# A change to a kernel

A Trainium2 kernel in Tile. Each change is traced through the code before it is run; then its result is given, and at the end why.

## The inputs

From the reference program:

~~~python
D_MODEL = 1024
BATCH = 1
SEQ = 256
DEPTH = 2
MIX_WIDTH = D_MODEL
ATTN_WIDTH = MIX_WIDTH // 2
POOL_WIDTH = MIX_WIDTH - ATTN_WIDTH
HEAD_DIM = 64
N_HEADS = ATTN_WIDTH // HEAD_DIM
N_KV_HEADS = 2
GROUP = N_HEADS // N_KV_HEADS
KV_WIDTH = N_KV_HEADS * HEAD_DIM
WINDOW = 128
BLOCK = 128
ROT_DIM = HEAD_DIM // 4
ROPE_THETA = 500000.0
POOL_WINDOWS = (2, 4, 8, 16)
N_POOL_GROUPS = len(POOL_WINDOWS)
POOL_GROUP_WIDTH = POOL_WIDTH // N_POOL_GROUPS
IN_WIDTH = ATTN_WIDTH + 2 * KV_WIDTH + POOL_WIDTH
D_FF = ((int(np.ceil(8 * D_MODEL / 3)) + 255) // 256) * 256
N_MOD = 6
EPS = 1e-6
NEG_INF = -1e30
MLA_HEADS = 4
MLA_NOPE = 128
MLA_ROPE = 64
MLA_V = 128
MLA_Q_RANK = 384
MLA_KV_RANK = 256
MLA_ROPE_BASE = 10000.0
Q_BLOCK = 128
GLA_HEADS = 4
GLA_DK = 32
GLA_DV = 64
GLA_GATE_RANK = 16
GLA_GATE_NORM = 16.0
GLA_CHUNK = 64
RET_HEADS = 4
RET_DK = 32
RET_DV = 64
RET_CHUNK = 64
RET_ROPE_BASE = 10000.0
D_IN = sum(IN_SIZES)
D_FF_2 = 2816
CONV_W = 3
def setup_inputs(seed=0):
    out = dict(first_inputs(seed))
    for name, value in second_inputs(seed + 1).items():
        if name != "x":
            out[name + "_2"] = value
    return out
def setup_inputs(seed=0):
    import zlib
    import numpy as np
    out = dict(_drawn_inputs(seed))
    spreads = {}
    factors = {'g_pre_mix': 3.156,
     'g_pre_ffn': 2.994,
     'mla_q_norm_2': 8.0,
     'mla_kv_norm_2': 4.106,
     'mla_out_norm_2': 4.298,
     'gla_b_gate_2': 8.0,
     'gla_out_norm_2': 8.0,
     'ret_out_norm_2': 8.0,
     'ffn_norm_2': 4.291,
     'ffn_conv_b_2': 6.21,
     'final_norm_2': 2.802}
    for name, (base, spread) in spreads.items():
        noise = np.random.default_rng([zlib.crc32(name.encode()), seed]).standard_normal(out[name].shape)
        drawn = base * np.exp(spread * noise) if base else spread * noise
        out[name] = __import__('jax').numpy.asarray(drawn.astype(out[name].dtype))
    for name, factor in factors.items():
        out[name] = (out[name] * factor).astype(out[name].dtype)
    return out
~~~

## The kernel

This version passes the check below. Parts that the changes do not touch are left out, as marked.

~~~python
from contextlib import ExitStack
import numpy as np
import concourse.bass as bass
import concourse.tile as tile
from concourse import mybir
from concourse._compat import with_exitstack
F32 = mybir.dt.float32
F32R = mybir.dt.float32r
BF16 = mybir.dt.bfloat16
I32 = mybir.dt.int32
AF = mybir.ActivationFunctionType
ALU = mybir.AluOpType
DBG = None
P = 128
D = 1024
KD = 8
DFF = 2816
NC = DFF // P
# ... lines 19 to 28 stand in the diff
    out["ident"] = np.eye(P, dtype=np.float32)
    bands = np.zeros((3, 4, P, P), np.float64)
    for g, w in enumerate((2, 4, 8, 16)):
        for t in range(2):
# ... lines 33 to 42 left out
    out["invf"] = np.tile(inv.astype(np.float32), (P, 2))
# ... lines 44 to 63 left out
    lm = np.zeros((P, 8, P), np.int32)
    for n, s in enumerate(LEVELS):
        upper = (i & s) != 0
        start = (i // s) * s
        end = start + s
        r = i[:, None]
        tm[:, n] = np.where(
            upper[None], (r >= start[None]) & (r <= i[None]), (r > i[None]) & (r < end[None])
# ... lines 72 to 82 stand in the diff
    nc = tc.nc
    act, dve, pool_e, pe, sp = nc.scalar, nc.vector, nc.gpsimd, nc.tensor, nc.sync
    cpool = ctx.enter_context(tc.tile_pool(name="cpool", bufs=1))
    wraw = ctx.enter_context(tc.tile_pool(name="wraw", bufs=RAW_BUFS))
    wsp = ctx.enter_context(tc.tile_pool(name="wsp", bufs=HI_BUFS))
    work = ctx.enter_context(tc.tile_pool(name="work", bufs=2))
    accp = ctx.enter_context(tc.tile_pool(name="accp", bufs=4, space=bass.MemoryType.PSUM))
    psp = ctx.enter_context(tc.tile_pool(name="psp", bufs=4, space=bass.MemoryType.PSUM))
    def acc_tile():
        return accp.tile([P, 512], F32, tag="acc", name="acc")
    def ps_tile():
        return psp.tile([P, 512], F32, tag="ps", name="ps")
    def stt(out, in0, scalar, in1, op0, op1):
        dve.scalar_tensor_tensor(out=out, in0=in0, scalar=scalar, in1=in1, op0=op0, op1=op1)
    def tt(out, in0, in1, op, eng=None):
        (eng or dve).tensor_tensor(out=out, in0=in0, in1=in1, op=op)
    def copy_act(out, in_, scale=1.0):
        act.activation(out=out, in_=in_, func=AF.Copy, scale=scale)
    def hi_lo(hi, lo, src):
        copy_act(hi, src)
        tt(lo, src, hi.bitcast(F32), ALU.subtract)
    def bcast(ap1d, n):
        return ap1d.rearrange("(o n) -> o n", o=1).to_broadcast([P, n])
    def dbg(name, ap):
        if DBG is not None:
            d = nc.dram_tensor("dbg_" + name, ap.shape, F32, kind="ExternalOutput").ap()
            DBG["dbg_" + name] = 1
            sp.dma_start(out=d, in_=ap)
    ident = cpool.tile([P, P], F32, name="ident")
    sp.dma_start(out=ident, in_=I["ident"])
    x_res = [cpool.tile([P, D], F32, name=f"x{t}") for t in range(2)]
    rows = cpool.tile([20, P], F32, name="rows")
    sp.dma_start(out=rows[0:8], in_=I["c"].rearrange("o (k p) -> (o k) p", p=P))
    sp.dma_start(out=rows[8:16], in_=I["pool_scale"].rearrange("l (k p) -> (l k) p", p=P))
    posi = cpool.tile([2, P], I32, name="posi")
    sp.dma_start(out=posi, in_=I["positions"].rearrange("o (t p) -> (o t) p", p=P))
    for t in range(2):
        sp.dma_start(out=x_res[t], in_=I["x"][0, t * P:(t + 1) * P, :])
    mhalf = cpool.tile([P, 8], F32, name="mhalf")
    pool_e.memset(mhalf, -0.5)
    ones_f = cpool.tile([P, P], F32, name="ones_f")
    pool_e.memset(ones_f, 1.0)
    ones = cpool.tile([P, P], F32R, name="ones")
    pool_e.tensor_copy(ones, ones_f)
    NH = NC // 2
# ... lines 128 to 133 left out
    xT_hi = cpool.tile([P, 2, KD, P], F32R, name="xT_hi")
    xT_lo = cpool.tile([P, 2, KD, P], F32R, name="xT_lo")
    def arena():
        parts = [cpool.tile([P, NH * 256], F32, tag=f"big{n}", name="arena") for n in range(4)]
        used = [0] * 4
        def take(*shape):
            n = int(np.prod(shape))
            w = next(i for i in range(4) if used[i] + n <= NH * 256)
            v = parts[w][:, used[w]:used[w] + n]
            used[w] += n
            if len(shape) == 2:
                v = v.rearrange("p (a b) -> p a b", b=shape[1])
            elif len(shape) == 3:
                v = v.rearrange("p (a b c) -> p a b c", b=shape[1], c=shape[2])
            return v
        return take
    def load_raw(src, a, n):
        raw = wraw.tile([P, CH], F32, tag="raw", name="raw")
        r = raw[:, :a * n].rearrange("p (a n) -> p a n", n=n)
        sp.dma_start(out=r, in_=src)
        return raw, r
    def load_split(src, a, n):
        raw, _ = load_raw(src, a, n)
        hi = wsp.tile([P, CH], F32R, tag="whi", name="whi")
        lo = wsp.tile([P, CH], F32R, tag="wlo", name="wlo")
# ... lines 159 to 162 left out
        pe.matmul(ps, lhsT=xh, rhs=wh, start=first, stop=False)
        pe.matmul(ps, lhsT=xh, rhs=wl, start=False, stop=False)
        pe.matmul(ps, lhsT=xl, rhs=wh, start=False, stop=last)
    def token_product(chunks, operand, done, rate=0):
        ps = {}
        held = {}
        n = len(chunks)
        for step in range(n + LAG):
            for t, j in ((0, step), (1, step - LAG)):
                if not 0 <= j < n:
                    continue
                src, a, width, items = chunks[j]
                if t == 0:
                    fill(int((j + 1) * rate) - int(j * rate))
                    held[j] = load_split(src, a, width)
                wh, wl = held[j]
                for idx, c0, c1, kt, key, first, last in items:
                    if first:
                        ps[t, key] = acc_tile()
                    xh, xl = operand(t, kt)
                    mm3(ps[t, key][:, :c1 - c0], xh, xl, wh[:, idx, c0:c1], wl[:, idx, c0:c1], first, last)
                    if last:
                        done(t, key, ps[t, key])
                if t == 1:
                    held.pop(j)
    def row_chunks(w, order):
        order = list(order)
        out_chunks = []
        for j, k in enumerate(order):
            items = [(0, half * 512, half * 512 + 512, k, half, j == 0, j == len(order) - 1) for half in range(2)]
            out_chunks.append((w[k * P:(k + 1) * P, :].rearrange("(k p) n -> p k n", p=P), 1, D, items))
        return out_chunks
    def col_chunks(w, blocks):
        out_chunks = []
        for key, c0, c1 in blocks:
            n = c1 - c0
            per = 4 if n <= 256 else 2
            for k0 in range(0, KD, per):
                src = w[k0 * P:(k0 + per) * P, c0:c1].rearrange("(k p) n -> p k n", p=P)
# ... lines 202 to 205 left out
    def fill(n):
        for _ in range(min(n, len(filler))):
            filler.pop(0)()
    x_operand = lambda t, kt: (xT_hi[:, t, kt, :], xT_lo[:, t, kt, :])
    def g_operand(g):
        return lambda t, kt: tuple(a[:, t * P:(t + 1) * P] for a in g_at(g, kt))
    def square_sum(src, n, acc):
        sq = work.tile([P, 512], BF16, tag="sq", name="sq", bufs=1)
        act.activation(out=sq[:, :n], in_=src, func=AF.Square, accum_out=acc)
# ... lines 215 to 227 stand in the diff
    def head_rstd(sq, heads, d):
        ss = work.tile([P, 8], F32, tag="hss", name="hss")
        dve.tensor_reduce(out=ss[:, :heads], in_=sq, axis=mybir.AxisListType.X, op=ALU.add)
        dve.tensor_scalar(out=ss[:, :heads], in0=ss[:, :heads], scalar1=1.0 / d, scalar2=EPS,
# ... lines 232 to 235 left out
    def to_xT(t, k0, src):
        ps = ps_tile()
        n = src.shape[-1] // P
        for k in range(n):
            pe.transpose(ps[:, k * P:(k + 1) * P], src[:, k * P:(k + 1) * P], ident)
        v = ps[:, :n * P].rearrange("p (k q) -> p k q", q=P)
# ... lines 242 to 255 stand in the diff
    act.activation(out=colT[:, :8], in_=ps[:, :8], func=AF.Silu)
    dve.tensor_copy(colT[:, 8:16], ps[:, 8:16])
# ... lines 258 to 282 stand in the diff
                              scalar2=None, op0=ALU.mult)
        magic = 1.5 * 2.0 ** 23
        dve.tensor_scalar(out=n, in0=ang, scalar1=float(1 / (2 * np.pi)), scalar2=magic, op0=ALU.mult, op1=ALU.add)
        dve.tensor_scalar(out=n, in0=n, scalar1=magic, scalar2=None, op0=ALU.subtract)
# ... lines 287 to 300 left out
        tt(c, c, m, ALU.add)
        dve.tensor_scalar(out=c, in0=c, scalar1=pi, scalar2=-pi, op0=ALU.min, op1=ALU.max)
        v = lambda a: a.rearrange("p (t f) -> p t f", t=2)
        act.activation(out=sn[:, :, 8:16], in_=v(ang), func=AF.Sin)
# ... lines 305 to 368 stand in the diff
        b = scr[:, heads:2 * heads, :]
        tt(a, dst[:, :, 0:16], cs[:, t:t + 1, :].to_broadcast(shape), ALU.mult)
        half = [P, heads, 8]
# ... lines 372 to 391 stand in the diff
            dbg(f"hT1_{l}_{t}", xT_hi[:, t].bitcast(F32))
        take = arena()
        prob1, probT1, prob0, probT0 = take(8, 256), take(2, 8, P), take(8, P), take(1, 8, P)
# ... lines 395 to 426 left out
        def on_q(t, ps):
# ... lines 428 to 481 left out
            def values():
                p4 = ps_tile()
                for h in range(8):
                    e = h // 4
                    for kb in range(nk):
                        pe.matmul(p4[64 * (h % 2):64 * (h % 2) + 64, (h // 2) * P:(h // 2) * P + P],
                                  lhsT=vz[kb if t else 0][:, 64 * e:64 * e + 64], rhs=probT[t][:, kb, h, :],
                                  start=kb == 0, stop=kb == nk - 1)
                hi_lo(xT_hi[:, t, 0:4, :], xT_lo[:, t, 0:4, :], p4.rearrange("p (k q) -> p k q", q=P))
# ... lines 491 to 496 left out
                      x_operand, on_proj, 2.4 if l == 0 else 1)
        for t in range(2):
            dbg(f"mT1_{l}_{t}", xT_hi[:, t].bitcast(F32))
# ... lines 500 to 534 stand in the diff
            cols = slice(c * P, c * P + P)
            ws = [load_split(w[:, cols].rearrange("(k p) n -> p k n", p=P), KD, P) for w in (wa, wb)]
            ps = acc_tile()
            for half, (wh, wl) in enumerate(ws):
                o = ps[:, half * 256:half * 256 + 256]
                for k in range(KD):
                    pe.matmul(o, lhsT=wh[:, k, :], rhs=xT_hi[:, :, k, :], start=k == 0, stop=False)
                    pe.matmul(o, lhsT=wh[:, k, :], rhs=xT_lo[:, :, k, :], start=False, stop=False)
# ... lines 543 to 632 stand in the diff
        def on_cq(t, ps):
            qnT, qrT = qnT_[t], qrT_[t]
            norm_cols(ps[:, :384], 384, qn, cz)
# ... lines 636 to 643 left out
                              start=k == 0, stop=k == 2)
            copy_act(qnT.rearrange("p k q -> p (k q)"), p3)
            p4 = ps_tile()
# ... lines 647 to 653 stand in the diff
            ct = rope_t[:, 0:1, tok].to_broadcast([P, 2, P])
            sn_ = rope_t[:, 1:2, tok].to_broadcast([P, 2, P])
            tt(qrT, pv[:, 0], ct, ALU.mult)
            tt(rt, pv[:, 1], sn_, ALU.mult)
            tt(qrT, qrT, rt, ALU.add)
        def on_ckv(t, ps):
# ... lines 660 to 680 left out
            p4 = ps_tile()
            for k in range(2):
                pe.matmul(p4, lhsT=ckT[:, k, :], rhs=ukh[:, k, :, 128:256], start=k == 0, stop=k == 1)
            dve.tensor_copy(vv[t], p4)
# ... lines 685 to 690 stand in the diff
            mx = work.tile([P, 4], F32, tag="mmx", name="mmx")
            sm = work.tile([P, 4], F32, tag="msm", name="msm")
            rd = work.tile([P, 4], F32, tag="mrd", name="mrd")
# ... lines 694 to 703 left out
            for b in range(2):
# ... lines 705 to 708 left out
                for n in range(2):
                    m = 2 * b + n
                    act.activation(out=mp[:, m, :w], in_=sv[:, n, :], func=AF.Exp, bias=mx[:, m:m + 1], scale=sc,
                                   accum_out=sm[:, m:m + 1])
# ... lines 713 to 725 left out
            hv = lambda a: a.rearrange("p (h d) -> p h d", h=4)
            up = lambda a: a.rearrange("p (h o) -> p h o", o=1).to_broadcast([P, 4, P])
# ... lines 728 to 732 left out
            r = head_rstd(hv(sq), 4, 128)
            tt(hv(o), hv(o), up(r), ALU.mult)
            tt(o, o, mon, ALU.mult)
# ... lines 736 to 742 stand in the diff
                pe.transpose(p2[:, n * P:n * P + P], gz[:, n * P:n * P + P], ident)
            copy_act(gT[:, 0, :], p2[:, 0:P], 32.0 ** -0.5)
# ... lines 745 to 751 stand in the diff
            pe.transpose(p2[0:16, 0:P], lrz, ident)
            pool_e.memset(lrT[0:17, :], 1.0)
            dve.tensor_copy(lrT[0:16, :], p2[0:16, 0:P])
# ... lines 755 to 757 left out
            act.activation(out=la[:, 0], in_=gk, func=AF.Abs)
            act.activation(out=la[:, 1], in_=la[:, 0], func=AF.Exp, scale=-1.0)
            act.activation(out=la[:, 1], in_=la[:, 1], func=AF.Ln, bias=1.0)
# ... lines 761 to 810 stand in the diff
            for h in range(4):
                c = slice(64 * h, 64 * h + 64)
                q = slice(h * P, h * P + P)
                if t:
                    pe.matmul(o[:, c], lhsT=sX[:, q], rhs=v[0][:, c], start=True, stop=False)
                pe.matmul(o[:, c], lhsT=sA[:, q], rhs=v[t][:, c], start=t == 0, stop=True)
        def on_rqkv(t, ps):
# ... lines 818 to 831 left out
            for kb in range(1 + t):
                for h in range(4):
                    rows_ = slice(32 * h, 32 * h + 32)
                    pe.matmul(p3[h][:, kb * P:kb * P + P], lhsT=rT[t - kb][rows_, 1, :], rhs=rT[t][rows_, 0, :],
                              start=True, stop=True)
# ... lines 837 to 868 stand in the diff
                    nxt(t)
            return done
# ... lines 871 to 901 stand in the diff
        'gla_b_gate_2', 'gla_out_norm_2', 'ret_out_norm_2', 'w_out_2', 'ffn_norm_2', 'ffn_w_up_2', 'ffn_conv_w_2',
        'ffn_conv_b_2', 'ffn_w_down_2', 'final_norm_2']
def kernel(**inputs):
# ... lines 905 to 908 left out
    values = {name: np.ascontiguousarray(inputs[name]) for name in _INS}
# ... lines 910 to 918 left out
~~~

## The check

Each version is built for the chip and then run in the instruction-level simulator with its race detector on. The run must end, and the outputs must be finite and agree with the reference within bounds. A version can fail by a data race, a semaphore race, a deadlock, NaN or inf, wrong values, a read of memory that it has not written, or a refusal by the build. The simulator fills memory that was never written with NaN and refuses most reads of bytes that still belong to an earlier tile. Tile gives a tile its slot at its first write; tiles of one tag take their slots in the order in which the code first writes them, while other ready work may be reordered; a deadlock over slots is found when the kernel is built.

## Change 1, to the kernel above

~~~diff
--- before.py
+++ after.py
@@ -19,10 +19,11 @@
 EPS = 1e-6
 NEG = -1e30
 LEVELS = (64, 32, 16, 8, 4, 2, 1)
-RAW_BUFS = 5
+RAW_BUFS = 4
 HI_BUFS = 5
 CH = 1024
 LAG = 3
+ON_PE = {(0, 1)}
 def _const_arrays():
     i = np.arange(P)
     out = {}
@@ -72,11 +73,11 @@
         )
         x = i[:, None] ^ i[None, :]
         lm[:, n] = (x >= s) & (x < 2 * s) & (diff > 0)
-    lm[:, 7] = np.eye(P)
     tm[:, 7] = i[:, None] > i[None]
     tm[:, 8] = i[:, None] <= i[None]
     out["tmat"] = (tm / 16.0).astype(np.float32)
-    out["lmask"] = lm
+    up = np.stack([(i & s_) != 0 for s_ in LEVELS])
+    out["lmask"] = np.ascontiguousarray(np.stack([lm[:, n, up[n]] for n in range(7)], 1))
     return out
 @with_exitstack
 def two_blocks_kernel(ctx: ExitStack, tc: tile.TileContext, I: dict, out: bass.AP):
@@ -215,13 +216,12 @@
     def rstd_of(parts, n, tag="rs"):
         ss = work.tile([P, 2], F32, tag=tag + "s", name="ss")
         for h, src in enumerate(parts):
-            square_sum(src, src.shape[-1], ss[:, h:h + 1])
+            sq = work.tile([P, 512], BF16, tag="sq", name="sq", bufs=1)
+            act.activation(out=sq[:, :src.shape[-1]], in_=src, func=AF.Square, scale=float(n ** -0.5),
+                           accum_out=ss[:, h:h + 1])
         ve = work.tile([P, 1], F32, tag=tag + "v", name="ve")
-        if len(parts) == 2:
-            tt(ve, ss[:, 0:1], ss[:, 1:2], ALU.add)
-            dve.tensor_scalar(out=ve, in0=ve, scalar1=1.0 / n, scalar2=EPS, op0=ALU.mult, op1=ALU.add)
-        else:
-            dve.tensor_scalar(out=ve, in0=ss[:, 0:1], scalar1=1.0 / n, scalar2=EPS, op0=ALU.mult, op1=ALU.add)
+        more = dict(scalar2=ss[:, 1:2], op1=ALU.add) if len(parts) == 2 else dict(scalar2=None)
+        pool_e.tensor_scalar(out=ve, in0=ss[:, 0:1], scalar1=EPS, op0=ALU.add, **more)
         r = work.tile([P, 1], F32, tag=tag + "r", name="rs")
         tt(r, ve, mhalf[:, 0:1], ALU.pow, pool_e)
         return r
@@ -242,14 +242,26 @@
         hi_lo(xT_hi[:, t, k0:k0 + n, :], xT_lo[:, t, k0:k0 + n, :], v)
     def norm_in(t, gain, shift=None):
         x = x_res[t]
-        r = rstd_of([x[:, :512], x[:, 512:]], D)
+        xs = []
         for h in range(2):
             s = slice(h * 512, h * 512 + 512)
-            y = work.tile([P, 512], F32, tag="hn", name="hn")
-            stt(y, x[:, s], r, gain[:, s], ALU.mult, ALU.mult)
+            y = work.tile([P, 512], F32, tag="hn", name="hn", bufs=4)
+            tt(y, x[:, s], gain[:, s], ALU.mult)
+            xs.append(y)
+        r = rstd_of([x[:, :512], x[:, 512:]], D)
+        dg = work.tile([P, P], F32, tag="dg", name="dg")
+        dve.tensor_scalar(out=dg, in0=ident, scalar1=r, scalar2=None, op0=ALU.mult)
+        for h in range(2):
+            ps = ps_tile()
             if shift is not None:
-                tt(y, y, shift[:, s], ALU.add)
-            to_xT(t, 4 * h, y)
+                for k in range(4):
+                    pe.matmul(ps[:, k * P:k * P + P], lhsT=shift[0:1, (4 * h + k) * P:(4 * h + k + 1) * P],
+                              rhs=ones_f[0:1, :], start=k == 0, stop=False)
+            for k in range(4):
+                pe.matmul(ps[:, k * P:k * P + P], lhsT=xs[h][:, k * P:k * P + P], rhs=dg,
+                          start=shift is None and k == 0, stop=k == 3)
+            v = ps.rearrange("p (k q) -> p k q", q=P)
+            hi_lo(xT_hi[:, t, 4 * h:4 * h + 4, :], xT_lo[:, t, 4 * h:4 * h + 4, :], v)
     ps = ps_tile()
     pe.transpose(ps[:, :16], rows[:16, :], ident[:16, :16])
     colT = cpool.tile([P, 16], F32, name="colT")
@@ -258,25 +270,31 @@
     masks = cpool.tile([P, 256], BF16, name="masks")
     identb = cpool.tile([P, P], BF16, name="identb")
     dve.tensor_copy(identb, ident)
-    b1 = ExitStack()
-    b1p = b1.enter_context(tc.tile_pool(name="b1p", bufs=1))
-    mask_f = b1p.tile([P, 256], F32, name="mask_f")
-    sp.dma_start(out=mask_f, in_=I["masks"])
-    dve.tensor_copy(masks, mask_f)
-    bands = b1p.tile([P, 3, 4, P], F32, name="bands")
-    cs = b1p.tile([P, 2, 16], F32, name="cs")
-    sn = b1p.tile([P, 2, 16], F32, name="sn")
+    def slot(tag, n=D, dtype=F32, bufs=1):
+        return cpool.tile([P, n], dtype, tag=tag, name=tag, bufs=bufs)
+    def split3(v, b, c):
+        return v.rearrange("p (a b c) -> p a b c", b=b, c=c)
+    def split2(v, b):
+        return v.rearrange("p (a b) -> p a b", b=b)
+    tables = slot("s_tab", 1536)
+    bands = split3(tables, 4, P)
+    cs = cpool.tile([P, 2, 16], F32, name="cs")
+    sn = cpool.tile([P, 2, 16], F32, name="sn")
+    c_rep = slot("s_crep")
     def block1_tables():
         sp.dma_start(out=bands, in_=I["bands"])
-        invf = b1p.tile([P, 2, 8], F32, name="invf")
+        mask_f = slot("s_mhl", 1024)[:, :256]
+        sp.dma_start(out=mask_f, in_=I["masks"])
+        dve.tensor_copy(masks, mask_f)
+        invf = cpool.tile([P, 2, 8], F32, name="invf")
         sp.dma_start(out=invf, in_=I["invf"].rearrange("p (t f) -> p t f", t=2))
-        posf = b1p.tile([2, P], F32, name="posf")
+        posf = cpool.tile([2, P], F32, name="posf")
         dve.tensor_copy(posf, posi)
         ps = ps_tile()
         pe.transpose(ps[:, :2], posf, ident[:2, :2])
-        pos = b1p.tile([P, 2], F32, name="pos")
+        pos = cpool.tile([P, 2], F32, name="pos")
         dve.tensor_copy(pos, ps[:, :2])
-        W = b1p.tile([P, 6, 16], F32, name="ropew")
+        W = cpool.tile([P, 6, 16], F32, name="ropew")
         ang, n, nh, nl, c, m = (W[:, j] for j in range(6))
         for t in range(2):
             dve.tensor_scalar(out=ang[:, 8 * t:8 * t + 8], in0=invf[:, t], scalar1=pos[:, t:t + 1],
@@ -305,64 +323,69 @@
         act.activation(out=cs[:, :, 0:8], in_=v(c), func=AF.Sin)
         dve.tensor_scalar(out=sn[:, :, 0:8], in0=sn[:, :, 8:16], scalar1=-1.0, scalar2=None, op0=ALU.mult)
         dve.tensor_copy(cs[:, :, 8:16], cs[:, :, 0:8])
-    def modulation(l, s, finish):
-        box = []
-        steps = []
+    def modulation(l, s, finish, on_pe):
+        box = {}
         def begin():
-            acc = b1p.tile([P, D], F32, tag="macc", name="macc", bufs=2)
-            box.append(acc)
-            pool_e.memset(acc, 0.0)
-            sp.dma_start(out=acc[0:1, :], in_=I["ada_b"][l:l + 1, s * D:(s + 1) * D])
+            if on_pe:
+                box["ps"] = [acc_tile() for h in range(2)]
+                box["b"] = slot("s_mhl")
+                sp.dma_start(out=box["b"][0:1, :], in_=I["ada_b"][l:l + 1, s * D:(s + 1) * D])
+                for h in range(2):
+                    pe.matmul(box["ps"][h], lhsT=ones_f[0:1, :], rhs=box["b"][0:1, h * 512:h * 512 + 512],
+                              start=True, stop=False)
+            else:
+                box["acc"] = slot("s_acc")
+                pool_e.memset(box["acc"], 0.0)
+                sp.dma_start(out=box["acc"][0:1, :], in_=I["ada_b"][l:l + 1, s * D:(s + 1) * D])
         def mac(k):
             src = I["ada_w"][l, k * P:(k + 1) * P, s * D:(s + 1) * D]
             _, r = load_raw(src.rearrange("(k p) n -> p k n", p=P), 1, D)
-            stt(box[0], r[:, 0, :], colT[:, k:k + 1], box[0], ALU.mult, ALU.add)
+            if on_pe:
+                for h in range(2):
+                    pe.matmul(box["ps"][h], lhsT=c_rep[:, k * P:k * P + P], rhs=r[:, 0, h * 512:h * 512 + 512],
+                              start=False, stop=k == KD - 1)
+            else:
+                stt(box["acc"], r[:, 0, :], colT[:, k:k + 1], box["acc"], ALU.mult, ALU.add)
         def end():
-            hi = b1p.tile([P, D], F32R, tag="mhi", name="mhi")
-            lo = b1p.tile([P, D], F32R, tag="mlo", name="mlo")
-            hi_lo(hi, lo, box[0])
             for h in range(2):
                 c = slice(h * 512, h * 512 + 512)
+                if on_pe:
+                    finish(c, box["ps"][h])
+                    continue
+                both = slot("s_mhl", 1024, F32R)
+                hi, lo = both[:, :512], both[:, 512:]
+                hi_lo(hi, lo, box["acc"][:, c])
                 ps = ps_tile()
-                pe.matmul(ps, lhsT=ones, rhs=hi[:, c], start=True, stop=False)
-                pe.matmul(ps, lhsT=ones, rhs=lo[:, c], start=False, stop=True)
+                pe.matmul(ps, lhsT=ones, rhs=hi, start=True, stop=False)
+                pe.matmul(ps, lhsT=ones, rhs=lo, start=False, stop=True)
                 finish(c, ps)
-        for k in range(KD):
-            steps.append(lambda k=k: ((begin() if k == 0 else None), mac(k), (end() if k == KD - 1 else None)))
-        return steps
+        return [lambda k=k: ((begin() if k == 0 else None), mac(k), (end() if k == KD - 1 else None))
+                for k in range(KD)]
     mods = {}
     def mod_tile(l, s, tag):
         if (l, s) not in mods:
-            mods[l, s] = b1p.tile([P, D], F32, tag=tag, name=tag, bufs=2)
+            mods[l, s] = slot(tag, bufs=2)
         return mods[l, s]
-    def mod_shift(l, s):
-        return modulation(l, s, lambda c, ps: copy_act(mod_tile(l, s, "ada_s")[:, c], ps))
-    def mod_gain(l, s, g, tag, plus):
+    def mod_shift(l, s, on_pe):
+        return modulation(l, s, lambda c, ps: copy_act(mod_tile(l, s, "s_shift")[0:1, c], ps[0:1, :]), on_pe)
+    def mod_gain(l, s, g, tag, plus, on_pe):
         gb = []
         def finish(c, ps):
             if not gb:
-                gb.append(b1p.tile([P, D], F32, tag="gb", name="gb"))
+                gb.append(slot("s_gb"))
                 sp.dma_start(out=gb[0], in_=bcast(g[l], D))
             stt(mod_tile(l, s, tag)[:, c], ps, plus, gb[0][:, c], ALU.add, ALU.mult)
-        return modulation(l, s, finish)
+        return modulation(l, s, finish, on_pe)
     def mod_steps(l, s):
+        on_pe = (l, s) in ON_PE
         if s in (0, 3):
-            return mod_shift(l, s)
-        g, tag, plus = {1: ("g_pre_mix", "ada_a", 1.0), 4: ("g_pre_ffn", "ada_a", 1.0),
-                        2: ("g_post_mix", "ada_g", 0.0), 5: ("g_post_ffn", "ada_g", 0.0)}[s]
-        return mod_gain(l, s, I[g], tag, plus)
+            return mod_shift(l, s, on_pe)
+        g, tag, plus = {1: ("g_pre_mix", "s_gain", 1.0), 4: ("g_pre_ffn", "s_gain", 1.0),
+                        2: ("g_post_mix", "s_gate", 0.0), 5: ("g_post_ffn", "s_gate", 0.0)}[s]
+        return mod_gain(l, s, I[g], tag, plus, on_pe)
     def plan(*sections):
         for l, s in sections:
             filler.extend(mod_steps(l, s))
-    def residual(t, ps, half, rstd=None, gain=None):
-        s = slice(half * 512, half * 512 + 512)
-        x = x_res[t][:, s]
-        if rstd is None:
-            tt(x, ps, x, ALU.add)
-            return
-        m = work.tile([P, 512], F32, tag="hn", name="rm")
-        stt(m, ps, rstd, gain[:, s], ALU.mult, ALU.mult)
-        tt(x, x, m, ALU.add)
     def rotate(dst, scr, heads, t):
         shape = [P, heads, 16]
         a = scr[:, 0:heads, :]
@@ -372,20 +395,44 @@
         tt(b[:, :, 0:8], dst[:, :, 8:16], sn[:, t:t + 1, 0:8].to_broadcast(half), ALU.mult)
         tt(b[:, :, 8:16], dst[:, :, 0:8], sn[:, t:t + 1, 8:16].to_broadcast(half), ALU.mult)
         tt(dst[:, :, 0:16], a, b, ALU.add)
-    def block1_layer(l):
+    def finish(l, gain, nxt):
+        got = {}
+        def done(t, key, ps):
+            got[t, key] = ps
+            if (t, 1 - key) not in got:
+                return
+            scaled = []
+            for h in range(2):
+                s = slice(h * 512, h * 512 + 512)
+                y = work.tile([P, 512], F32, tag="hn", name="rm", bufs=4)
+                tt(y, got[t, h], gain[:, s], ALU.mult)
+                scaled.append(y)
+            r = rstd_of([got[t, 0], got[t, 1]], D)
+            for h in range(2):
+                x = x_res[t][:, h * 512:h * 512 + 512]
+                stt(x, scaled[h], r, x, ALU.mult, ALU.add)
+            dbg(f"b1_{l}_{'ff' if nxt is None else 'mix'}_{t}", x_res[t])
+            if nxt:
+                nxt(t)
+        return done
+    def mix1(l):
         if l == 0:
-            plan((0, 0), (0, 1))
-            fill(16)
+            for k in range(KD):
+                act.activation(out=c_rep[:, k * P:k * P + P], in_=ones_f, func=AF.Copy, scale=colT[:, k:k + 1])
+            first = [mod_steps(0, 0), mod_steps(0, 1)]
+            for k in range(KD):
+                first[0][k]()
+                first[1][k]()
             block1_tables()
             plan((0, 2), (0, 3), (0, 4))
         else:
             plan((1, 3), (1, 4))
         a_m, s_m = mods[l, 1], mods[l, 0]
-        b_in = b1p.tile([P, 1280], F32, tag="b_in", name="b_in")
+        b_in = slot("s_bias", 1280)
         sp.dma_start(out=b_in, in_=bcast(I["b_in"][l], 1280))
-        sink = b1p.tile([P, 8], F32, tag="sink", name="sink")
+        sink = cpool.tile([P, 8], F32, tag="sink", name="sink")
         sp.dma_start(out=sink, in_=bcast(I["sinks"][l], 8))
-        pw = b1p.tile([P, 4, P], F32, tag="pw", name="pw")
+        pw = split2(slot("s_pw", 512), P)
         sp.dma_start(out=pw, in_=I["pool_w"][l].rearrange("g c d -> c g d"))
         for t in range(2):
             norm_in(t, a_m, s_m)
@@ -500,35 +547,23 @@
             dbg(f"qz1_{l}_{t}", qz[t])
         fill(len(filler))
         g_m, a_f, s_f = mods[l, 2], mods[l, 4], mods[l, 3]
-        def finish(gain, nxt):
-            got = {}
-            def done(t, key, ps):
-                got[t, key] = ps
-                if (t, 1 - key) not in got:
-                    return
-                r = rstd_of([got[t, 0], got[t, 1]], D)
-                for h in range(2):
-                    residual(t, got[t, h], h, r, gain)
-                dbg(f"b1_{l}_{'ff' if nxt is None else 'mix'}_{t}", x_res[t])
-                if nxt:
-                    nxt(t)
-            return done
         token_product(row_chunks(I["w_out"][l], (4, 5, 6, 7, 0, 1, 2, 3)), x_operand,
-                      finish(g_m, lambda t: norm_in(t, a_f, s_f)))
+                      finish(l, g_m, lambda t: norm_in(t, a_f, s_f)))
+    def ffn1(l):
         if l == 0:
             plan((0, 5), (1, 0), (1, 1), (1, 2))
         else:
             plan((1, 5))
         gt = g_tiles()
         def gate(c, ps):
-            s = work.tile([P, 256], F32, tag="sg", name="sg")
+            s = work.tile([P, 512], F32, tag="hn", name="sg", bufs=4)[:, :256]
             act.activation(out=s, in_=ps[:, 0:256], func=AF.Silu)
-            g = work.tile([P, 256], F32, tag="gr", name="gr")
+            g = work.tile([P, 512], F32, tag="hn", name="gr", bufs=4)[:, :256]
             tt(g, ps[:, 256:512], s, ALU.mult)
             hi_lo(*g_at(gt, c), g)
         wide_product(I["w_gate"][l], I["w_up"][l], gate)
         fill(8)
-        token_product(row_chunks(I["w_down"][l], range(NC)), g_operand(gt), finish(mods[l, 5], None), 0.5)
+        token_product(row_chunks(I["w_down"][l], range(NC)), g_operand(gt), finish(l, mods[l, 5], None), 0.5)
         fill(len(filler))
     def wide_product(wa, wb, gate):
         for c in range(NC):
@@ -543,90 +578,88 @@
                     pe.matmul(o, lhsT=wl[:, k, :], rhs=xT_hi[:, :, k, :], start=False, stop=k == KD - 1)
             gate(c, ps)
             fill(1)
-    for l in range(2):
-        block1_layer(l)
-    b1.close()
-    b2p = ctx.enter_context(tc.tile_pool(name="b2p", bufs=1))
-    rope_t = b2p.tile([P, 2, 256], F32, name="rope_t")
-    sp.dma_start(out=rope_t, in_=I["rope_t"].rearrange("p (c t) -> p c t", c=2))
-    rope_k = b2p.tile([P, 2, 192], F32, name="rope_k")
-    sp.dma_start(out=rope_k, in_=I["rope_k"])
-    decay = b2p.tile([P, 2, 4, P], F32, name="decay")
-    sp.dma_start(out=decay, in_=I["decay"])
-    tmat = b2p.tile([P, 9, P], F32, name="tmat")
-    sp.dma_start(out=tmat, in_=I["tmat"])
-    lmask = b2p.tile([P, 8, P], I32, name="lmask")
-    sp.dma_start(out=lmask, in_=I["lmask"])
-    def gain_tile(src, n, tag, pool=None):
-        g = (pool or b2p).tile([P, n], F32, tag=tag, name=tag)
-        sp.dma_start(out=g, in_=bcast(src, n))
+    mix1(0)
+    ffn1(0)
+    mix1(1)
+    decay = split3(slot("s_gain", bufs=2), 4, P)
+    s_rope = slot("s_gain", bufs=2)
+    rope_t = split2(s_rope[:, :512], 256)
+    rope_k = split2(s_rope[:, 512:896], 192)
+    t_low = split2(slot("s_shift", bufs=2), P)
+    s_out = slot("s_shift", bufs=2)
+    s_misc = slot("s_bias", 1280)
+    lmask = slot("s_lmask", 448, I32)
+    t_high = split2(cpool.tile([P, P], F32, tag="s_thigh", name="t_high"), P)
+    s_tab = slot("s_tab", 1536)
+    def block2_tables():
+        sp.dma_start(out=t_low, in_=I["tmat"][:, 0:8, :])
+        sp.dma_start(out=t_high, in_=I["tmat"][:, 8:9, :])
+        sp.dma_start(out=split2(lmask, 64), in_=I["lmask"])
+        sp.dma_start(out=rope_t, in_=I["rope_t"].rearrange("p (c t) -> p c t", c=2))
+        sp.dma_start(out=rope_k, in_=I["rope_k"])
+        sp.dma_start(out=decay, in_=I["decay"])
+    gw, crow, ccol = s_tab[0:17, 0:128], s_tab[0:88, 128:256], s_tab[:, 256:344]
+    vg = [s_tab[:, 344 + 256 * t:600 + 256 * t] for t in range(2)]
+    vr = [s_tab[:, 856 + 256 * t:1112 + 256 * t] for t in range(2)]
+    lrT = s_tab[:, 1368:1496]
+    qn, kvn = s_misc[:, 0:384], s_misc[:, 384:640]
+    rT = [split2(s_misc[:, 640 + 256 * t:896 + 256 * t], P) for t in range(2)]
+    k128 = s_misc[:, 1152:1280]
+    mon, grn = s_out[:, :512], s_out[:, 512:]
+    def gain_tile(src):
+        g = cpool.tile([P, D], F32, tag="gain", name="gain")
+        sp.dma_start(out=g, in_=bcast(src, D))
         return g
-    def block2_layer(l):
-        an = gain_tile(I["attn_norm_2"][l], D, "gain", cpool)
-        qn = gain_tile(I["mla_q_norm_2"][l], 384, "qn")
-        kvn = gain_tile(I["mla_kv_norm_2"][l], 256, "kvn")
-        mon = gain_tile(I["mla_out_norm_2"][l], 512, "mon")
-        grn = b2p.tile([P, 512], F32, tag="grn", name="grn")
+    def small_params(l):
+        sp.dma_start(out=gw[0:16, :], in_=I["gla_w_gate_2"][l])
+        sp.dma_start(out=gw[16:17, :], in_=I["gla_b_gate_2"][l:l + 1, :])
+        sp.dma_start(out=qn, in_=bcast(I["mla_q_norm_2"][l], 384))
+        sp.dma_start(out=kvn, in_=bcast(I["mla_kv_norm_2"][l], 256))
+        sp.dma_start(out=mon, in_=bcast(I["mla_out_norm_2"][l], 512))
         sp.dma_start(out=grn[:, 0:256], in_=bcast(I["gla_out_norm_2"][l], 256))
         sp.dma_start(out=grn[:, 256:512], in_=bcast(I["ret_out_norm_2"][l], 256))
-        gw = b2p.tile([17, P], F32, tag="gw", name="gw")
-        sp.dma_start(out=gw[0:16, :], in_=I["gla_w_gate_2"][l])
-        sp.dma_start(out=gw[16:17, :], in_=I["gla_b_gate_2"][l:l + 1, :])
-        crow = b2p.tile([88, P], F32, tag="crow", name="crow")
         sp.dma_start(out=crow[0:66, :], in_=I["ffn_conv_w_2"][l].rearrange("w (c p) -> (w c) p", p=P))
         sp.dma_start(out=crow[66:88, :], in_=I["ffn_conv_b_2"][l].rearrange("(c p) -> c p", p=P))
+    block2_tables()
+    small_params(0)
+    an = gain_tile(I["attn_norm_2"][0])
+    ffn1(1)
+    slots = [slot("s_gate", bufs=2), slot("s_gate", bufs=2), slot("s_gb"), slot("s_acc"), slot("s_mhl"),
+             slot("s_crep"), slot("s_pw", 512), slot("s_x1"), slot("s_x2")]
+    q_l, k_l = slots[0:3:2], slots[1:4:2]
+    ya = [slots[4][:, 512 * t:512 * t + 512] for t in range(2)]
+    yb = [slots[5][:, 512 * t:512 * t + 512] for t in range(2)]
+    sgl = split2(slots[6], 256)
+    sA, sX = slots[7][:, :512], slots[7][:, 512:]
+    sq, la = slots[8][:, :512], split2(slots[8][:, 512:896], P)
+    def block2_layer(l, an):
         ps = ps_tile()
         pe.transpose(ps[:, :88], crow, ident[:88, :88])
-        ccol = b2p.tile([P, 88], F32, tag="ccol", name="ccol")
         copy_act(ccol, ps[:, :88])
         take = arena()
-        uqn = take(3, 4, P)
-        uqr = take(2, 3, 256)
-        ukv = take(2, 1024)
+        ukv, uqn = take(2, 1024), take(3, 4, P)
+        uqr = [take(3, 256), take(3, 256)]
         wq = I["mla_w_uq_2"][l].rearrange("(k p) (h c) -> p k h c", p=P, h=4)
         for k in range(3):
             sp.dma_start(out=uqn[:, k], in_=wq[:, k, :, 0:128])
-            sp.dma_start(out=uqr[:, 0, k].rearrange("p (h c) -> p h c", h=4), in_=wq[:, k, :, 128:192])
+            sp.dma_start(out=uqr[0][:, k].rearrange("p (h c) -> p h c", h=4), in_=wq[:, k, :, 128:192])
         sp.dma_start(out=ukv, in_=I["mla_w_ukv_2"][l].rearrange("(k p) n -> p k n", p=P))
-        halves = lambda n: uqr[:, n].rearrange("p k (h c) -> p (k h) c", h=4)
+        halves = lambda n: uqr[n].rearrange("p k (h c) -> p (k h) c", h=4)
         pool_e.tensor_copy(halves(1)[:, :, 0:32], halves(0)[:, :, 32:64])
         pool_e.tensor_copy(halves(1)[:, :, 32:64], halves(0)[:, :, 0:32])
         for t in range(2):
             norm_in(t, an)
-        cqT = take(3, P)
-        ckT = take(2, P)
-        cz = take(384)
+        fn = gain_tile(I["ffn_norm_2"][l])
+        knT, qnT_ = [take(4, P), take(4, P)], [take(4, P), take(4, P)]
+        vv = [take(512), take(512)]
+        qrT_, gT_ = [take(2, P), take(2, P)], [take(2, P), take(2, P)]
+        cqT, cz, ckT, gz = take(3, P), take(384), take(2, P), take(256)
+        both = take(512)
+        rt, kr = split2(both[:, :256], P), split2(both[:, 256:], 64)
+        rr = both.rearrange("p (n h d) -> p n h d", n=2, h=8)
         krT = [take(P), take(P)]
-        knT = [take(4, P), take(4, P)]
-        vv = [take(512), take(512)]
-        qnT_ = [take(4, P), take(4, P)]
-        qrT_ = [take(2, P), take(2, P)]
-        rt = take(2, P)
-        kr = take(4, 64)
-        tmp = lambda tag, *shape: b2p.tile([P, *shape], F32, tag=tag, name=tag)
-        mp = tmp("mp", 4, 256)
-        mpT = tmp("mpT", 2, 4, P)
-        q_l = mp.rearrange("p a b -> p (a b)").rearrange("p (a b) -> p a b", b=P)
-        k_l = mpT.rearrange("p k h q -> p (k h) q")
-        ya = [tmp(f"ya{t}", 512) for t in range(2)]
-        yb = tmp("yb", 512)
-        gz = tmp("gz", 256)
-        vg = [tmp(f"vg{t}", 256) for t in range(2)]
-        vr = [tmp(f"vr{t}", 256) for t in range(2)]
-        sgl = tmp("sgl", 2, 256)
-        lrT = tmp("lrT", P)
-        gT_ = [tmp(f"gT{t}", 2, P) for t in range(2)]
-        k128 = tmp("k128", P)
-        rT = [tmp(f"rT{t}", 2, P) for t in range(2)]
-        sA = tmp("sA", 512)
-        sX = tmp("sX", 512)
-        sq = tmp("sq2", 512)
-        la = tmp("la", 3, P)
-        rr = tmp("rr", 2, 8, 32)
-        sg2 = tmp("sg2", 512)
-        fE = q_l
-        gps = {}
         deferred = {}
+        qk = {}
         def norm_cols(ps, n, gain, dst):
             r = rstd_of([ps], n, "rb")
             stt(dst, ps, r, gain, ALU.mult, ALU.mult)
@@ -647,7 +680,7 @@
             for n in range(4):
                 for k in range(3):
                     pair = slice(P * (n % 2), P * (n % 2) + P)
-                    w = uqr[:, n // 2, k, pair]
+                    w = uqr[n // 2][:, k, pair]
                     pe.matmul(p4[:, n * P:n * P + P], lhsT=w, rhs=cqT[:, k, :], start=k == 0, stop=k == 2)
             pv = p4.rearrange("p (s h q) -> p s h q", s=2, q=P)
             tok = slice(t * P, t * P + P)
@@ -685,6 +718,8 @@
             mla(t)
         def mla(t):
             qnT, qrT = qnT_[t], qrT_[t]
+            mp = split2(q_l[t], 256)
+            mpT = split3(k_l[t], 4, P)
             nk = 1 + t
             w = nk * P
             sc = 192.0 ** -0.5
@@ -736,7 +771,13 @@
             deferred[t] = lambda: to_xT(t, 0, o)
         def on_gqkv(t, ps):
             gT = gT_[t]
-            copy_act(gz[:, :256], ps[:, :256])
+            copy_act(gz, ps[:, :256])
+            qk[t] = work.tile([P, 4], F32, tag="qk", name="qk")
+            prod = la[:, 0]
+            tt(prod, gz[:, 0:128], gz[:, 128:256], ALU.mult)
+            dve.tensor_reduce(out=qk[t], in_=prod.rearrange("p (h d) -> p h d", h=4), axis=mybir.AxisListType.X,
+                              op=ALU.add)
+            dve.tensor_scalar(out=qk[t], in0=qk[t], scalar1=float(32.0 ** -0.5), scalar2=None, op0=ALU.mult)
             dve.tensor_copy(vg[t], ps[:, 256:512])
             p2 = ps_tile()
             for n in range(2):
@@ -745,7 +786,10 @@
             copy_act(gT[:, 1, :], p2[:, P:2 * P])
         def on_gg(t, ps):
             gT = gT_[t]
+            fl = split2(q_l[t], P)
+            kl = split2(k_l[t], P)
             act.activation(out=sgl[:, t], in_=ps[:, 16:272], func=AF.Silu)
+            tt(sgl[:, t], sgl[:, t], grn[:, 0:256], ALU.mult)
             lrz = work.tile([P, 16], F32, tag="lrz", name="lrz")
             dve.tensor_copy(lrz, ps[:, 0:16])
             p2 = ps_tile()
@@ -761,50 +805,40 @@
             stt(la[:, 2], gk, 0.0, la[:, 1], ALU.min, ALU.subtract)
             for half in range(2):
                 p4 = ps_tile()
-                if half == 0:
-                    pe.matmul(p4, lhsT=la[:, 2], rhs=tmat[:, 0:4, :], start=True, stop=True)
+                if half == 0 or t == 0:
+                    pe.matmul(p4, lhsT=la[:, 2], rhs=t_low[:, 4 * half:4 * half + 4, :], start=True, stop=True)
                 else:
-                    pe.matmul(p4[:, 0:384], lhsT=la[:, 2], rhs=tmat[:, 4:7, :], start=True, stop=True)
-                    pe.matmul(p4[:, 384:512], lhsT=la[:, 2], rhs=tmat[:, 7 + t, :], start=True, stop=True)
-                act.activation(out=fE[:, 4 * half:4 * half + 4, :].rearrange("p a b -> p (a b)"), in_=p4, func=AF.Exp)
-            ks = k_l[:, 0:7, :]
-            nq = 8 if t else 7
-            tt(ks, fE[:, :7, :], gT[:, 1:2, :].to_broadcast([P, 7, P]), ALU.mult)
+                    pe.matmul(p4[:, 0:384], lhsT=la[:, 2], rhs=t_low[:, 4:7, :], start=True, stop=True)
+                    pe.matmul(p4[:, 384:512], lhsT=la[:, 2], rhs=t_high[:, 0, :], start=True, stop=True)
+                act.activation(out=q_l[t][:, 512 * half:512 * half + 512], in_=p4, func=AF.Exp)
+            nq = 7 + t
+            tt(kl[:, :7, :], fl[:, :7, :], gT[:, 1:2, :].to_broadcast([P, 7, P]), ALU.mult)
             if t == 0:
-                tt(k128, fE[:, 7, :], gT[:, 1, :], ALU.mult)
-            tt(q_l[:, :nq, :], fE[:, :nq, :], gT[:, 0:1, :].to_broadcast([P, nq, P]), ALU.mult)
-            pool_e.memset(sA, 0.0)
-            for group in range(2):
-                p5 = [ps_tile() for h in range(4)]
-                for lev in range(4 * group, 4 * group + 4):
-                    for h in range(4):
-                        rows_ = slice(32 * h, 32 * h + 32)
-                        kk = ks[rows_, lev, :] if lev < 7 else gT[rows_, 1, :]
-                        qq = q_l[rows_, lev, :] if lev < 7 else gT[rows_, 0, :]
-                        c = (lev % 4) * P
-                        if lev < 7:
-                            pe.matmul(p5[h][:, c:c + 64], lhsT=kk, rhs=upper(qq, lev), start=True, stop=True)
-                        else:
-                            pe.matmul(p5[h][:, c:c + P], lhsT=kk, rhs=qq, start=True, stop=True)
+                tt(k128, fl[:, 7, :], gT[:, 1, :], ALU.mult)
+            tt(fl[:, :nq, :], fl[:, :nq, :], gT[:, 0:1, :].to_broadcast([P, nq, P]), ALU.mult)
+            p5 = [ps_tile() for h in range(4)]
+            for lev in range(7):
                 for h in range(4):
-                    for lev in range(4 * group, 4 * group + 4):
-                        c = (lev % 4) * P
-                        a = sA[:, h * P:h * P + P]
-                        if lev < 7:
-                            b = LEVELS[lev]
-                            dve.copy_predicated(upper(a, lev), upper(lmask[:, lev, :], lev),
-                                                p5[h][:, c:c + 64].rearrange("p (n s) -> p n s", s=b))
-                        else:
-                            dve.copy_predicated(a, lmask[:, lev, :], p5[h][:, c:c + P])
+                    rows_ = slice(32 * h, 32 * h + 32)
+                    pe.matmul(p5[h][:, 64 * lev:64 * lev + 64], lhsT=kl[rows_, lev, :],
+                              rhs=upper(fl[rows_, lev, :], lev), start=True, stop=True)
+            for h in range(4):
+                a = sA[:, h * P:h * P + P]
+                dve.tensor_scalar(out=a, in0=ident, scalar1=qk[t][:, h:h + 1], scalar2=None, op0=ALU.mult)
+                for lev in range(7):
+                    m = lambda v: v.rearrange("p (n s) -> p n s", s=LEVELS[lev])
+                    dve.copy_predicated(upper(a, lev), m(lmask[:, 64 * lev:64 * lev + 64]),
+                                        m(p5[h][:, 64 * lev:64 * lev + 64]))
             if t:
                 p6 = [ps_tile() for h in range(4)]
                 for h in range(4):
                     rows_ = slice(32 * h, 32 * h + 32)
-                    pe.matmul(p6[h][:, 0:P], lhsT=k128[rows_, :], rhs=q_l[rows_, 7, :], start=True, stop=True)
+                    pe.matmul(p6[h][:, 0:P], lhsT=k128[rows_, :], rhs=fl[rows_, 7, :], start=True, stop=True)
                 for h in range(4):
                     copy_act(sX[:, h * P:h * P + P], p6[h][:, 0:P])
-            gps[t] = ps_tile()
-            values(gps[t][:, 0:256], t, vg)
+            p7 = ps_tile()
+            values(p7[:, 0:256], t, vg)
+            copy_act(yb[t][:, 0:256], p7[:, 0:256])
         def upper(a, lev):
             return a.rearrange("p (n u s) -> p n u s", u=2, s=LEVELS[lev])[:, :, 1, :]
         def values(o, t, v):
@@ -837,32 +871,35 @@
             for h in range(4):
                 for kb in range(1 + t):
                     tt((sA, sX)[kb][:, h * P:h * P + P], p3[h][:, kb * P:kb * P + P], decay[:, kb, h], ALU.mult)
-            values(gps[t][:, 256:512], t, vr)
+            p5 = ps_tile()
+            values(p5[:, 0:256], t, vr)
+            copy_act(yb[t][:, 256:512], p5[:, 0:256])
         def on_rg(t, ps):
-            act.activation(out=sg2[:, 256:512], in_=ps[:, 0:256], func=AF.Silu)
-            tt(sg2[:, 256:512], sg2[:, 256:512], grn[:, 256:512], ALU.mult)
-            tt(sg2[:, 0:256], sgl[:, t], grn[:, 0:256], ALU.mult)
-            o = yb
+            sg = gz
+            act.activation(out=sg, in_=ps[:, 0:256], func=AF.Silu)
+            tt(sg, sg, grn[:, 256:512], ALU.mult)
+            o = yb[t]
             hv = lambda a: a.rearrange("p (h d) -> p h d", h=8)
-            act.activation(out=sq, in_=gps[t], func=AF.Square)
+            act.activation(out=sq, in_=o, func=AF.Square)
             r = head_rstd(hv(sq), 8, 64)
-            tt(hv(o), hv(gps[t]), r.rearrange("p (h o) -> p h o", o=1).to_broadcast([P, 8, 64]), ALU.mult)
-            tt(o, o, sg2, ALU.mult)
+            tt(hv(o), hv(o), r.rearrange("p (h o) -> p h o", o=1).to_broadcast([P, 8, 64]), ALU.mult)
+            tt(o[:, 0:256], o[:, 0:256], sgl[:, t], ALU.mult)
+            tt(o[:, 256:512], o[:, 256:512], sg, ALU.mult)
             to_xT(t, 4, o)
         table = {"cq": on_cq, "ckv": on_ckv, "gqkv": on_gqkv, "gg": on_gg, "rqkv": on_rqkv, "rg": on_rg}
         def on_proj(t, key, ps):
             if key == "rg":
                 deferred[t]()
             table[key](t, ps)
-        blocks = (("cq", 0, 384), ("ckv", 384, 704), ("gqkv", 704, 1216), ("gg", 1216, 1488),
+        blocks = (("gqkv", 704, 1216), ("gg", 1216, 1488), ("cq", 0, 384), ("ckv", 384, 704),
                   ("rqkv", 1488, 2000), ("rg", 2000, 2256))
         token_product(col_chunks(I["w_in_2"][l], blocks), x_operand, on_proj)
         for t in range(2):
             dbg(f"mT2_{l}_{t}", xT_hi[:, t].bitcast(F32))
-        fn = gain_tile(I["ffn_norm_2"][l], D, "gain", cpool)
         def finish(nm, nxt):
             def done(t, key, ps):
-                residual(t, ps, key)
+                x = x_res[t][:, key * 512:key * 512 + 512]
+                tt(x, ps, x, ALU.add)
                 if key == 1:
                     dbg(f"b2_{l}_{nm}_{t}", x_res[t])
                 if key == 1 and nxt:
@@ -871,31 +908,39 @@
         token_product(row_chunks(I["w_out_2"][l], range(KD)), x_operand, finish('mix', lambda t: norm_in(t, fn)))
         gt = g_tiles()
         def gate(c, ps):
-            r = work.tile([P, 256], F32, tag="sg", name="cr")
+            r = work.tile([P, 512], F32, tag="hn", name="cr", bufs=4)[:, :256]
             w = lambda n: ccol[:, n * NC + c:n * NC + c + 1]
             act.activation(out=r, in_=ps[:, 0:256], func=AF.Identity, scale=w(2), bias=w(3))
             stt(r[:, 1:], ps[:, 0:255], w(1), r[:, 1:], ALU.mult, ALU.add)
             stt(r[:, 2:], ps[:, 0:254], w(0), r[:, 2:], ALU.mult, ALU.add)
             act.activation(out=r, in_=r, func=AF.Silu)
-            g = work.tile([P, 256], F32, tag="gr", name="gr")
+            g = work.tile([P, 512], F32, tag="hn", name="gr", bufs=4)[:, :256]
             tt(g, ps[:, 256:512], r, ALU.mult)
             hi_lo(*g_at(gt, c), g)
         up = I["ffn_w_up_2"][l]
         wide_product(up[:, :DFF], up[:, DFF:], gate)
-        fin = None
-        if l == 1:
-            fin = gain_tile(I["final_norm_2"], D, "gain", cpool)
+        nxt = gain_tile(I["final_norm_2"] if l == 1 else I["attn_norm_2"][1])
+        if l == 0:
+            small_params(1)
         def last(t):
+            scaled = []
+            for h in range(2):
+                s = slice(h * 512, h * 512 + 512)
+                y = work.tile([P, 512], F32, tag="hn", name="on", bufs=4)
+                tt(y, x_res[t][:, s], nxt[:, s], ALU.mult)
+                scaled.append(y)
             r = rstd_of([x_res[t][:, :512], x_res[t][:, 512:]], D)
             for h in range(2):
-                s = slice(h * 512, h * 512 + 512)
-                o = work.tile([P, 512], F32, tag="hn", name="on")
-                stt(o, x_res[t][:, s], r, fin[:, s], ALU.mult, ALU.mult)
-                sp.dma_start(out=out[0, t * P:(t + 1) * P, s], in_=o)
+                if h:
+                    dve.tensor_scalar(out=scaled[h], in0=scaled[h], scalar1=r, scalar2=None, op0=ALU.mult)
+                else:
+                    copy_act(scaled[h], scaled[h], r)
+                sp.dma_start(out=out[0, t * P:(t + 1) * P, h * 512:h * 512 + 512], in_=scaled[h])
         token_product(row_chunks(I["ffn_w_down_2"][l], range(NC)), g_operand(gt),
                       finish('ff', last if l == 1 else None))
+        return nxt
     for l in range(2):
-        block2_layer(l)
+        an = block2_layer(l, an)
 _INS = ['x', 'c', 'positions', 'ada_w', 'ada_b', 'w_in', 'b_in', 'sinks', 'pool_w', 'pool_scale', 'w_out', 'w_gate',
         'w_up', 'w_down', 'g_pre_mix', 'g_post_mix', 'g_pre_ffn', 'g_post_ffn', 'attn_norm_2', 'w_in_2',
         'mla_q_norm_2', 'mla_w_uq_2', 'mla_kv_norm_2', 'mla_w_ukv_2', 'mla_out_norm_2', 'gla_w_gate_2',
~~~

### Trace

1. Hunks in order.
 - Constants: `RAW_BUFS` 5 to 4, `ON_PE`; `lmask` becomes [128,7,64].
 - `rstd_of`: Square scaled by n^-0.5, epsilon and sum on Pool.
 - `norm_in`: gain first, then transpose and rstd by matmul with `dg`, shift by K=1 matmuls.
 - Block 1 pool removed; `slot` tags `s_tab`, `s_crep`, `s_mhl`, `s_acc`, `s_shift`, `s_gain`, `s_gate`, `s_gb`, `s_bias`, `s_pw`.
 - Modulation: `on_pe` path in two `acc` banks.
 - `finish`, `mix1`/`ffn1` split; gates use `hn` with 4 buffers.
 - Block 2: views in reused slots, arena order, GLA before MLA, diagonal by `qk`, 448 columns of `p5`, outputs to `yb[t]`, moved gains, new `last`.

2. `lmask`. `up` is 7 by 128 with 64 true each; `lm[:, n, up[n]]` is [128,64], and the stack gives [128,7,64], 448 words, equal to the tile. Upper queries stay in ascending order, which is the order of `upper(...)` as rhs. For lev 0, `m` gives [P,1,64]; for lev 6 it gives [P,64,1]. The destination `upper(a, lev)` has the same shapes.

3. Diagonal. Was `sA` cleared? `pool_e.memset(sA, 0.0)` is gone, but `tensor_scalar(out=a, in0=ident, scalar1=qk...)` writes all 128 columns of each head before the predicated copies. The diagonal value is sum q·k times 32^-0.5, as the old scaled `gT[:,0]` times `gT[:,1]` gave. `qk` has two buffers: t=0 is written at step 3, t=1 at step 6, and gg reads at 7 and 10. `prod` sits in `la[:,0]`, which gg writes only from step 7.

4. `rstd_of`. The accumulator now holds sums already divided by n. One part: ss0+EPS; two parts: ss0+EPS+ss1. Both operands are [P,1] fp32 in SBUF, so Pool never touches PSUM. Values equal the old ones to rounding.

5. `norm_in`. `xs[h]` is [128 tokens, 512]; lhsT block k gives out[m,n] = xs[n, kP+m]·r[n], the wanted transpose. Do the flags lose columns? With shift, k=0 carries start and clears the bank's bits; k=1..3 find clear bits and overwrite; the second loop adds onto set bits. Without shift, `shift is None and k == 0` starts, and k=1..3 overwrite. The Trainium skill's page on PSUM describes exactly that: `first_mm` once per bank, later groups in disjoint columns, and `last_mm` having no effect. The shift is not multiplied by r, as before. Only row 0 of the shift tile is written and only row 0 is read: `shift[0:1, ...]`. The K=1 matmul starts at row 0 and the K=128 one covers it, so they are not separate row tiles.

6. `on_pe` for (0,1). Two `acc` banks of four are held, before any token product. Bias by `ones_f[0:1]` with start=True over all 512 columns, then eight macs with start=False. c_rep column block k is silu(c)[k·128+p] on partition p, so each output row is silu(c)·W on top of the bias. `c_rep` is written before the first step. ScalarE takes a [P,1] pointer scale, and that operand is in SBUF.

7. `s_mhl`, one slot. Order: `box["b"]` at first[1][0]; `both` twice at first[0][7]; `mask_f`; then later sections. Each tile's last read is traced before the next tile's first write: no cycle. `s_acc` and `s_gb` go section by section, also serial.

8. Two-slot tags. `s_gain`: (0,1), (0,4), (1,1) in ffn1(0), (1,4) in mix1(1), then `s_rope` and `decay`. (1,4) is last read by `norm_in` inside mix1(1), before `block2_tables`. `s_shift`: (1,0), (1,3), then `t_low`, `s_out`; same. `s_gate`: (1,2) is read in mix1(1), (1,5) in ffn1(1), while `slots[0:2]` are made after ffn1(1). `s_tab` and `s_bias`: `bands` and `b_in` belong to mix1 only.

9. Do views overlap? `s_tab`: 0-128, 128-256, 256-344, 344-856, 856-1368, 1368-1496 of 1536. `s_misc`: 384, 640, 1152, 1280. `slots[8]`: `sq` 0-512, `la` 512-896. `q_l` is slots 0 and 2; `k_l` is slots 1 and 3. Disjoint.

10. Arena, 4 parts of 2816. ukv 2048 in part 0; uqn 1536 in 1; uqr 768 fills part 0 to 2816, then 1 to 2304. knT: 1 to 2816, 2 to 512; qnT 1536; vv 2560; qrT fills 2 to 2816, then 3 at 256. gT 768, cqT 1152, cz 1536, ckT 1792, gz 2048, both 2560, krT 2688, 2816. It fits exactly, so `next(...)` never runs out on the printed takes. `rt`/`kr` share bytes with `rr`, but rqkv follows ckv. `gz` as `sg` in rg comes after its transposes.

11. MLA and GLA share `q_l[t]`, `k_l[t]`. gg for t=1 ends at step 10; MLA begins only after the ckv chunks, steps 15 and up. In gg, `fl[:, 7]` at t=0 goes to `k128` before anything changes it, and nq=7 leaves it alone. t=1 takes index 8 from `t_high`. In-place products cover the same elements.

12. PSUM slots. `p5` takes four `ps` tiles; `p4` and `gk` have been read already, and `gps`, which used to stay held, is gone. `p6` waits for `p5`'s copies, then `p7`. Each `p5[h]` bank gets only row tile h, so no two row tiles share a bank. The residual path holds four `acc` tiles as before.

13. `hn`, four slots: `finish` takes two, released by its `stt`; `norm_in` takes two; the gates take two. No ring exceeds four unfinished tiles without earlier readers being free to run.

14. Gains. `an` is read in `norm_in` before `fn` is written; `fn` is read in the w_out product before `nxt` is written. `small_params(1)` rewrites `qn`, `gw`, `crow`, `mon`, `grn` after their last layer-0 readers; `ccol`, still a separate range, is rewritten in layer 1.

15. Space. Named slots come to about 64.5 KiB against the larger old pool, about 63 KiB. `hn` +4, `sg`/`gr` -4, `dg` +1, raw -4. The net falls by about 1 KiB.

16. Filler. `mods[0,5]` is read after 30 steps; (0,5) ends at 8. `mods[1,5]` ends within the 22 of `wide_product`.

17. Lines of `mla`, `on_ckv` and `on_rqkv` are partly left out; the printed parts use names that still exist. No fault found. The riskiest access is the partial-start accumulation in `norm_in`, closed by `start=k == 0` over disjoint columns; next is slot reuse, closed by the trace order in step 8. The forecast is a pass.

Verdict before the run: it passes the check (chance of passing: 82 in 100).

### Result

The version passed the check.

## Why change 1 passed

A near version deadlocked:

~~~text
DeadlockException: Deadlock detected!
Tile s_acc_120 (needed by I-121, InstDMACopy from kernel.py::332) is waiting for a slot of tag 's_acc' (without tag= or offset=, a tile's tag is its name) of pool 'cpool' (bufs=1); all of that tag's slots are held by s_acc_112.
Tile s_tab_4119 (needed by I-6325, InstMemset from kernel.py::797) is waiting for a slot of tag 's_tab' (without tag= or offset=, a tile's tag is its name) of pool 'cpool' (bufs=1); all of that tag's slots are held by s_tab_100.
[cut]
~~~

From that version to this one:

~~~diff
--- before.py
+++ after.py
@@ -257,8 +257,8 @@
                 for k in range(4):
                     pe.matmul(ps[:, k * P:k * P + P], lhsT=shift[0:1, (4 * h + k) * P:(4 * h + k + 1) * P],
-                              rhs=ones_f[0:1, :], start=True, stop=False)
+                              rhs=ones_f[0:1, :], start=k == 0, stop=False)
             for k in range(4):
                 pe.matmul(ps[:, k * P:k * P + P], lhsT=xs[h][:, k * P:k * P + P], rhs=dg,
-                          start=shift is None, stop=True)
+                          start=shift is None and k == 0, stop=k == 3)
             v = ps.rearrange("p (k q) -> p k q", q=P)
             hi_lo(xT_hi[:, t, 4 * h:4 * h + 4, :], xT_lo[:, t, 4 * h:4 * h + 4, :], v)
@@ -329,5 +329,5 @@
             if on_pe:
                 box["ps"] = [acc_tile() for h in range(2)]
-                box["b"] = slot("s_acc")
+                box["b"] = slot("s_mhl")
                 sp.dma_start(out=box["b"][0:1, :], in_=I["ada_b"][l:l + 1, s * D:(s + 1) * D])
                 for h in range(2):
~~~

The rule is Tile's, shown by the message: a tag with one buffer gives its slot to the next tile only after every access to the earlier tile. `mix1` interleaves `first[0][k]()` and `first[1][k]()`. Section (0,0) holds its `s_acc` tile from `begin` to `end` at k=7.

In the near version, section (0,1) also took `slot("s_acc")` for its bias at k=0. The message says `s_acc_120` waits on `s_acc_112`. Releasing that holder needs (0,0)'s later `mac` steps. Those likely cannot finish: (0,1)'s raw tiles wait for matmuls behind the bias, and only four raw buffers exist. Blocked SP issue may contribute. The `s_tab_4119` wait is likely downstream.

Here the bias uses `slot("s_mhl")`. Its only readers are the two bias matmuls in `begin`; `both` first writes that tag at (0,0)'s k=7, so the slot is freed first.

The other differing lines, in `norm_in`, concern a separate fault, not run because the build stopped. With `start=True` for every shift block, each start clears the bank's written bits, as the Trainium skill's PSUM page states. Blocks k=0 to 2 would then be overwritten by the scaling matmul and lose the shift. `start=k == 0` clears once; the other blocks overwrite, then accumulate.

The trace in hindsight. The forecast was right. Step 7 decided it: the `s_mhl` bias tile is read out before `both` is written. Step 5 closed the written-bit risk. Step 15 is false: "the larger old pool, about 63 KiB" should be 62816 bytes, 61.3 KiB, for `b2p`; against 66024 bytes of new slots, "falls by about 1 KiB" becomes a rise of 168 bytes before padding. Step 5's "so they are not separate row tiles", for K=1 beside K=128, is an inference that a simulator pass does not settle for the chip. Step 17 leaves lines of `mla`, `on_ckv` and `on_rqkv` unread. The pass settles the slot-cycle and space doubts for the build.

To carry over. When two sections are interleaved and share a one-buffer tag, check that the first tile's last access comes before the second's first write. For several column blocks whose accumulation groups are open at once in one PSUM bank × quadrant, check that only the first matmul there carries the start flag.
